# A change to a kernel

A Trainium2 kernel in Tile for eight cores. Each change is traced through the code before it is run; then its result is given, and at the end why.

## The inputs

From the reference program:

~~~python
D_MODEL = 1024
BATCH = 1
SEQ = 256
DEPTH = 1
MOBA_HEAD_DIM = 64
MOBA_HEADS = (D_MODEL // 2) // MOBA_HEAD_DIM
MOBA_WIDTH = MOBA_HEADS * MOBA_HEAD_DIM
MOBA_BLOCK = 256
MOBA_TOPK = 3
Q_BLOCK = 128
GLA_HEADS = 4
GLA_VAL_DIM = (D_MODEL // 2) // GLA_HEADS
GLA_KEY_DIM = GLA_VAL_DIM // 2
GLA_VWIDTH = GLA_HEADS * GLA_VAL_DIM
GLA_KWIDTH = GLA_HEADS * GLA_KEY_DIM
GLA_GATE_RANK = 16
GLA_GATE_TAU = 16.0
GLA_CHUNK = 64
MIX_WIDTH = MOBA_WIDTH + GLA_VWIDTH
IN_COLS = 3 * MOBA_WIDTH + 2 * GLA_KWIDTH + 2 * GLA_VWIDTH + GLA_GATE_RANK
D_FF = 256 * ((8 * D_MODEL // 3 + 255) // 256)
CONV_WIDTH = 3
ROPE_THETA = 10000.0
EPS = 1e-6
kernel_name = "hymba_moba_gla_convglu"
_drawn_inputs = setup_float32
def setup_float32(seed: int = 0) -> dict:
    key = jax.random.key(0)
    ks = jax.random.split(key, 16)
    f32 = jnp.float32
    D, L = D_MODEL, DEPTH
    nrm = lambda k, shape, fan: jax.random.normal(k, shape, f32) * (fan ** -0.5)
    return {
        "x": jax.random.normal(ks[0], (BATCH, SEQ, D), f32),
        "attn_norm_g": 1.0 + 0.02 * jax.random.normal(ks[1], (L, D), f32),
        "w_in": nrm(ks[2], (L, D, IN_COLS), D),
        "w_gate_up": nrm(ks[3], (L, GLA_GATE_RANK, GLA_KWIDTH), GLA_GATE_RANK),
        "b_gate": 0.1 * jax.random.normal(ks[4], (L, GLA_KWIDTH), f32),
        "gla_norm_g": 1.0 + 0.02 * jax.random.normal(ks[5], (L, GLA_HEADS, GLA_VAL_DIM), f32),
        "w_out": nrm(ks[6], (L, MIX_WIDTH, D), MIX_WIDTH),
        "ffn_norm_g": 1.0 + 0.02 * jax.random.normal(ks[7], (L, D), f32),
        "w_ffn_up": nrm(ks[8], (L, D, 2 * D_FF), D),
        "conv_w": nrm(ks[9], (L, CONV_WIDTH, 2 * D_FF), CONV_WIDTH),
        "conv_b": 0.02 * jax.random.normal(ks[10], (L, 2 * D_FF), f32),
        "w_ffn_down": nrm(ks[11], (L, D_FF, D), D_FF),
        "final_norm_g": 1.0 + 0.02 * jax.random.normal(ks[12], (D,), f32),
    }
def setup_float32(seed=0):
    import zlib
    import numpy as np
    out = dict(_drawn_inputs(seed))
    spreads = {}
    factors = {'attn_norm_g': 2.83,
     'b_gate': 3.184,
     'gla_norm_g': 6.462,
     'ffn_norm_g': 4.105,
     'conv_b': 4.192,
     'final_norm_g': 2.892}
    for name, (base, spread) in spreads.items():
        noise = np.random.default_rng([zlib.crc32(name.encode()), seed]).standard_normal(out[name].shape)
        drawn = base * np.exp(spread * noise) if base else spread * noise
        out[name] = __import__('jax').numpy.asarray(drawn.astype(out[name].dtype))
    for name, factor in factors.items():
        out[name] = (out[name] * factor).astype(out[name].dtype)
    return out
def setup_inputs():
    return {k: jnp.asarray(v).astype(jnp.bfloat16) for k, v in setup_float32(0).items()}
~~~

## The kernel

This version passes the check below.

~~~python
import contextlib
import numpy as np
import ml_dtypes
import concourse.bass as bass
from concourse import mybir
BF = mybir.dt.bfloat16
F32 = mybir.dt.float32
AF = mybir.ActivationFunctionType
OP = mybir.AluOpType
AX = mybir.AxisListType
RG = [list(range(8))]
S = 256
EPS = 1e-6
FT = [(0, 128), (128, 128), (256, 96)]
def input_shard_spec():
    ax = ("core_a", "core_b", "hbm")
    return {"w_out": (None, None, ax), "w_ffn_down": (None, ax, None)}
def _consts():
    bf = ml_dtypes.bfloat16
    p = np.arange(128)[:, None]
    n = np.arange(128)[None, :]
    dup = (p % 64 == n % 64).astype(np.float32)
    pos = np.arange(S, dtype=np.float64)[None, :]
    d = np.arange(128)[:, None] % 64
    inv = 1.0 / (10000.0 ** ((d % 32) / 32.0))
    ang = pos * inv
    cs = np.where(p < 64, np.cos(ang), np.where(d < 32, -np.sin(ang), np.sin(ang)))
    sel = [(4 * (p % 16) + q == np.arange(64)[None, :]).astype(np.float32) for q in range(4)]
    j = np.arange(64)[None, :]
    sel += [((p % 16 == j // 4) & (p // 16 == 2 * (j % 4) + c)).astype(np.float32) for c in range(2)]
    k = np.arange(64)
    blk = np.where(k[:, None] // 4 == k[None, :] // 4, 1.0 / 1024, 0.0).astype(np.float32)
    return (np.concatenate([dup, cs], 1).astype(bf),
            np.concatenate(sel, 1).astype(bf), blk)
def kernel(tc, ins, outs):
    nc = tc.nc
    dcs_np, sel_np, blk_np = _consts()
    dcs_d = nc.inline_tensor(dcs_np, name="c_dcs")
    sel_d = nc.inline_tensor(sel_np, name="c_sel")
    blk_d = nc.inline_tensor(blk_np, name="c_blk")
    pe, ve, ac, gp, sy = nc.tensor, nc.vector, nc.scalar, nc.gpsimd, nc.sync
    w_in = ins["w_in"][0].rearrange("(k p) c -> p k c", p=128)
    x_d = ins["x"][0]
    ET = mybir.EngineType
    with tc.sbuf_pool(name="sb", bufs=1) as P, tc.psum_pool(name="ps", bufs=1) as Q, \
            tc.manual_schedule(engines={ET.PE, ET.Activation, ET.DVE, ET.SP, ET.Pool}), contextlib.ExitStack() as stack:
        def sb(shape, dt, name):
            return P.tile(shape, dt, name=name)
        def ps(shape, dt, name, bank):
            return Q.tile(shape, dt, name=name, tag=f"b{bank}")
        xin = [sb([128, 1024], BF, f"x{i}") for i in range(2)]
        prm = sb([8, 128], BF, "prm")
        dcs = sb([128, 384], BF, "dcs")
        wA = sb([128, 8, 16], BF, "wA")
        wB = sb([128, 8, 2, 64], BF, "wB")
        wD = sb([128, 8, 2, 128], BF, "wD")
        wC = sb([128, 8, 4, 64], BF, "wC")
        gup = sb([16, 64], BF, "gup")
        bB = sb([128, 64], BF, "bB")
        gB = sb([128, 64], BF, "gB")
        sy.dma_start(out=xin[0][:], in_=x_d[0:128, :])
        pid = sy.partition_id()
        o64 = pid * 64
        hh = pid // 2
        oth = (hh * 4 + 1 - pid) * 64
        ac.dma_start(out=prm[:], in_=ins["attn_norm_g"][0].rearrange("(k p) -> k p", p=128))
        ac.dma_start(out=xin[1][:], in_=x_d[128:256, :])
        ac.preload_act_table_set("natural_log_exp_and_others")
        sy.dma_start(out=wA[:], in_=w_in[:, :, 3072:3088])
        sy.dma_start(out=wB[:, :, 0, :], in_=w_in[:, :, bass.ds(hh * 64 + 1536, 64)])
        sy.dma_start(out=wB[:, :, 1, :], in_=w_in[:, :, bass.ds(hh * 64 + 1792, 64)])
        sy.dma_start(out=gup[:], in_=ins["w_gate_up"][0][:, bass.ds(hh * 64, 64)])
        sy.dma_start(out=bB[:], in_=ins["b_gate"][0, bass.ds(hh * 64, 64)].partition_broadcast(128))
        sy.dma_start(out=wD[:, :, 1, 0:64], in_=w_in[:, :, bass.ds(o64 + 512, 64)])
        sy.dma_start(out=dcs[:], in_=dcs_d[:])
        sy.dma_start(out=wD[:, :, 0, 0:64], in_=w_in[:, :, bass.ds(o64, 64)])
        sy.dma_start(out=wC[:, :, 0, :], in_=w_in[:, :, bass.ds(o64 + 2560, 64)])
        sy.dma_start(out=wC[:, :, 1, :], in_=w_in[:, :, bass.ds(o64 + 2048, 64)])
        sy.dma_start(out=wC[:, :, 2, :], in_=w_in[:, :, bass.ds(oth + 2048, 64)])
        sy.dma_start(out=wC[:, :, 3, :], in_=w_in[:, :, bass.ds(o64 + 1024, 64)])
        gcol = sb([128, 1], BF, "gcol")
        sy.dma_start(out=gB[:], in_=ins["gla_norm_g"].rearrange("o h d -> o (h d)")[0, bass.ds(o64, 64)].partition_broadcast(128))
        wO = sb([128, 8, 128], BF, "wO")
        wo_d = ins["w_out"][0].rearrange("(s r q) d -> s q r d", s=2, q=64)
        for s in range(2):
            sy.dma_start(out=wO[s * 64:(s + 1) * 64], in_=wo_d[s])
        sy.dma_start(out=gcol[:], in_=ins["ffn_norm_g"].rearrange("o d -> d o")[bass.ds(pid * 128, 128), :])
        cvr = sb([8, 352], BF, "cvr")
        sy.dma_start(out=cvr[0:6, :], in_=ins["conv_w"][0].rearrange("j (h c) -> (j h) c", h=2)[:, bass.ds(pid * 352, 352)])
        sy.dma_start(out=cvr[6:8, :], in_=ins["conv_b"].rearrange("o (h c) -> (o h) c", h=2)[:, bass.ds(pid * 352, 352)])
        wU = [sb([128, 4, 2, 352], BF, f"wU{k}") for k in range(2)]
        wu_d = ins["w_ffn_up"][0].rearrange("(k p) (h c) -> p k h c", p=128, h=2)
        def load_up(k, h):
            sy.dma_start(out=wU[k][:, :, h, :], in_=wu_d[:, k * 4:k * 4 + 4, h, bass.ds(pid * 352, 352)])
        load_up(0, 0)
        load_up(0, 1)
        load_up(1, 0)
        load_up(1, 1)
        wF = sb([128, 3, 1024], BF, "wF")
        wf_d = ins["w_ffn_down"][0]
        sel = sb([128, 384], BF, "sel")
        blk = sb([64, 64], F32, "blk")
        fg = sb([64, 256], BF, "fg")
        dup, cs = dcs[:, 0:128], dcs[:, 128:384]
        one = sb([128, 128], BF, "one")
        ve.memset(one[:], 1.0)
        wrm = sb([128, 512], BF, "wrm")
        ve.memset(wrm[:], 0.0)
        eps = sb([128, 1], F32, "eps")
        ve.memset(eps[:], EPS)
        inv1k = sb([128, 1], BF, "inv1k")
        ve.memset(inv1k[:], 1.0 / 1024)
        lr = sb([16, 256], BF, "lr")
        c18 = sb([128, 192], BF, "c18")
        ve.memset(c18[:], 0.125)
        ident = sb([128, 128], BF, "ident")
        U = sb([128, 128], BF, "U")
        Bm = sb([128, 128], BF, "Bm")
        Dm = sb([128, 128], BF, "Dm")
        mneg = sb([128, 128], BF, "mneg")
        kh = sb([128, 4, 256], BF, "kh")
        msk = sb([128, 2, 192], BF, "msk")
        hs = [sb([128, 2, 258], BF, f"hs{t}") for t in range(3)]
        xsl = sb([128, 2, 128], BF, "xsl")
        cR = sb([128, 256], F32, "cR")
        R = sb([128, 256], F32, "R")
        gp.affine_select(ident[:], one[:], [[1, 128]], OP.is_equal, 0.0, base=0, channel_multiplier=-1)
        gp.affine_select(U[:], one[:], [[1, 128]], OP.is_ge, 0.0, base=0, channel_multiplier=-1)
        gp.affine_select(Bm[:], one[:], [[32, 4], [0, 32]], OP.is_ge, 0.0, base=15, channel_multiplier=-1)
        gp.tensor_tensor(Dm[:], U[:], Bm[:], OP.subtract)
        gp.affine_select(mneg[:], wrm[:, 0:128], [[-1, 128]], OP.is_ge, 1e30, base=0, channel_multiplier=1)
        for h in range(4):
            ve.memset(kh[:, h], 0.0)
        def warm(n, bank):
            w = ps([128, 512], F32, f"wm{nc.next_id()}", bank)
            for _ in range(n):
                pe.matmul(w[:], lhsT=wrm[:, 0:128], rhs=wrm[:], start=True, stop=True)
        warm(4, 5)
        ss = sb([128, 2], F32, "ss")
        rs = sb([128, 2], F32, "rs")
        junk = sb([128, 1024], BF, "junk")
        xR = sb([128, 8, 256], BF, "xR")
        xT = sb([128, 8, 256], BF, "xT")
        wAg = sb([128, 8, 16], BF, "wAg")
        gat = sb([128, 8], F32, "gat")
        pg = ps([128, 8], BF, "pg", 7)
        pxT = [[ps([128, 4, 128], BF, f"pxT{i}{b}", ((0, 1), (3, 4))[i][b]) for b in range(2)] for i in range(2)]
        def gain(eng, out, in_, k0, k1):
            eng.tensor_tensor(out[:, k0:k1], in_[:, k0:k1], gat[:, k0:k1].unsqueeze(2).to_broadcast([128, k1 - k0, out.shape[-1]]), OP.mult)
        pe.transpose(pg[:], prm[0:8, :], ident[0:8, 0:8])
        ve.tensor_copy(gat[:], pg[:])
        for i in range(2):
            for k in range(8):
                pe.transpose(pxT[i][k // 4][:, k % 4, :], xin[i][:, k * 128:(k + 1) * 128], ident[:])
            ac.activation(junk[:], xin[i][:], AF.Square, accum_out=ss[:, i:i + 1])
            for b in range(2):
                ve.tensor_copy(xR[:, 4 * b:4 * b + 4, i * 128:(i + 1) * 128], pxT[i][b][:])
        gain(gp, wAg, wA, 0, 8)
        gain(gp, xT, xR, 6, 8)
        gp.tensor_copy(wD[:, :, 1, 64:96], wD[:, :, 1, 32:64])
        gp.tensor_copy(wD[:, :, 1, 96:128], wD[:, :, 1, 0:32])
        gp.tensor_copy(wD[:, :, 0, 64:96], wD[:, :, 0, 32:64])
        gp.tensor_copy(wD[:, :, 0, 96:128], wD[:, :, 0, 0:32])
        for r in range(2):
            gp.affine_select(msk[:, r, 0:128], c18[:, 0:128], [[64, 4], [1, 32]], OP.is_ge, 0.0, base=32 * r,
                             channel_multiplier=-1)
            gp.affine_select(msk[:, r, 128:192], c18[:, 0:64], [[64, 2], [1, 32]], OP.is_ge, 0.0, base=32 * r,
                             channel_multiplier=-1)
        for t in range(3):
            gp.memset(hs[t][:, :, 0:2], 0.0)
        gain(ve, xT, xR, 0, 3)
        gain(ve, xT, xR, 3, 6)
        lms = sb([128, 2], F32, "lms")
        rs16 = sb([128, 2], BF, "rs16")
        nrs = sb([128, 2], F32, "nrs")
        ac.activation(lms[:], ss[:], AF.Ln, bias=eps[:], scale=1.0 / 1024)
        ac.activation(rs16[:], lms[:], AF.Exp, scale=-0.5)
        ac.activation(rs[:], lms[:], AF.Exp, scale=-0.5)
        R_p = ps([128, 256], F32, "R_p", 7)
        lz = ps([16, 256], F32, "lz", 2)
        def lzm(i, ks):
            for k in ks:
                pe.matmul(lz[:, i * 128:(i + 1) * 128], lhsT=wAg[:, k, :], rhs=xR[:, k, i * 128:(i + 1) * 128],
                          start=(k == 0), stop=(k == 7))
        lzm(0, range(8))
        lzm(1, range(8))
        ac.copy(lr[:], lz[:])
        for i in range(2):
            pe.matmul(R_p[:, i * 128:(i + 1) * 128], lhsT=rs16[:, i:i + 1].to_broadcast([128, 128]), rhs=ident[:], start=True, stop=True)
        qk = [ps([128, 256], F32, f"qk{s}", (2, 4)[s]) for s in range(2)]
        def proj(s, ks):
            for k in ks:
                pe.matmul(qk[s][:], lhsT=wD[:, k, s, :], rhs=xT[:, k, :], start=(k == 0), stop=(k == 7))
        gqk = ps([128, 256], F32, "gqk", 3)
        def gproj(ks):
            for k in ks:
                pe.matmul(gqk[:], lhsT=wB[:, k].rearrange("p s c -> p (s c)"), rhs=xT[:, k, :], start=(k == 0), stop=(k == 7))
        za = sb([128, 2, 64], F32, "za")
        q2 = sb([128, 256], BF, "q2")
        k2 = sb([128, 256], BF, "k2")
        kr = sb([128, 256], BF, "kr")
        ls = sb([128, 2, 2, 64], BF, "ls")
        gqs = sb([128, 256], BF, "gqs")
        rf = sb([128, 4], F32, "rf")
        qx = sb([128, 256], BF, "qx")
        kx = sb([128, 4, 256], BF, "kx")
        qh = sb([128, 256], BF, "qh")
        mx = sb([128, 2], F32, "mx")
        sm = sb([128, 2], F32, "sm")
        pr = sb([128, 384], BF, "pr")
        vn = sb([128, 2, 192], BF, "vn")
        ex = sb([128, 2, 64], F32, "ex")
        gs = sb([128, 2, 64], F32, "gs")
        AT = sb([128, 6, 2, 32], BF, "AT")
        ATf = AT[:].rearrange("p j r t -> p (j r t)")
        osq = sb([128, 2, 128], BF, "osq")
        ors = sb([128, 2], F32, "ors")
        yn = sb([128, 2, 128], BF, "yn")
        yT = sb([128, 256], BF, "yT")
        pt = sb([128, 384], BF, "pt")
        hv = [slice(i * 128, (i + 1) * 128) for i in range(2)]
        Y = sb([128, 8, 256], BF, "Y")
        X1 = sb([128, 8, 256], BF, "X1")
        SSs = [sb([128, 8], F32, f"SS{i}") for i in range(2)]
        xr = sb([128, 2, 128], BF, "xr")
        drs = [sb([128, 1024], BF, f"drecv{a}") for a in range(2)]
        FGs = [sb([64, 8, 256], BF, f"FG{a}") for a in range(2)]
        cc = stack.enter_context(tc.collective(
            replica_groups=RG, shared_outs=[t[:] for t in (Y, X1, *SSs, xr, *drs, *FGs)], sems=18))
        gproj(range(3))
        zn = ps([128, 2, 64], F32, "zn", 0)
        zs = sb([128, 2, 64], F32, "zs")
        for i in range(2):
            pe.matmul(zn[:, i, :], lhsT=lr[:, i * 128:(i + 1) * 128], rhs=gup[:], start=True, stop=True)
        gproj(range(3, 8))
        for i in range(2):
            ve.scalar_tensor_tensor(zs[:, i], zn[:, i], rs[:, i:i + 1], bB[:], OP.mult, OP.add)
        ac.copy(R[:], R_p[:])
        ac.activation(za[:], zs[:], AF.Abs)
        ac.activation(za[:], za[:], AF.Exp, scale=-1.0)
        ac.activation(za[:], za[:], AF.Ln, bias=1.0)
        ve.tensor_tensor(cR[:], cs, R[:], OP.mult)
        ve.tensor_tensor(gqs[:], gqk[:], R[:], OP.mult)
        ve.tensor_scalar(nrs[:], rs[:], -1.0, None, OP.mult)
        ve.tensor_scalar(lms[:], lms[:], -0.5, None, OP.mult)
        proj(1, range(5))
        gd = [ps([128, 256], F32, f"gd{s}", (0, 6)[s]) for s in range(2)]
        for s in (0, 1):
            hs_ = slice(64 * s, 64 * s + 64)
            pe.matmul(gd[s][:], lhsT=dup[hs_, :], rhs=gqs[hs_, :], start=True, stop=True)
        proj(1, range(5, 8))
        for i in range(2):
            ve.scalar_tensor_tensor(ls[:, i], zs[:, i].unsqueeze(1).to_broadcast([128, 2, 64]), 0.0,
                                    za[:, i].unsqueeze(1).to_broadcast([128, 2, 64]), OP.min, OP.subtract)
        ve.tensor_tensor(k2[:], qk[1][:], cR[:], OP.mult)
        G = ps([128, 2, 256], F32, "G", 1)
        l0, l1 = [ls[:, i].rearrange("p c d -> p (c d)") for i in range(2)]
        pe.matmul(G[:, 0, 0:128], lhsT=l0, rhs=U[:], start=True, stop=True)
        pe.matmul(G[:, 0, 128:256], lhsT=l0, rhs=one[:], start=True, stop=False)
        pe.matmul(G[:, 0, 128:256], lhsT=l1, rhs=U[:], start=False, stop=True)
        pe.matmul(G[:, 1, 0:128], lhsT=l0, rhs=Dm[:], start=True, stop=True)
        pe.matmul(G[:, 1, 128:256], lhsT=l1, rhs=Dm[:], start=True, stop=True)
        proj(0, range(4))
        kd = ps([128, 256], F32, "kd", 5)
        pe.matmul(kd[:], lhsT=dup, rhs=k2[:], start=True, stop=True)
        proj(0, range(4, 8))
        G4 = G[:, 0].rearrange("p (j r t) -> p j r t", j=4, r=2)
        for r in range(2):
            lo = slice(64 * r, 64 * r + 64)
            ac.activation(rf[lo, :], G4[lo, :, r, 15], AF.Copy, scale=1.0 / 16)
        ac.activation(qx[:], G[:, 1], AF.Exp, scale=1.0 / 16)
        def kexp(j):
            n = 64 * (j + 1)
            ac.activation(kx[:, j, 0:n], G[:, 0, 0:n], AF.Exp, bias=rf[:, j:j + 1], scale=-1.0 / 16)
        def khat(j):
            n = 64 * (j + 1)
            ve.tensor_tensor(kh[:, j, 0:n], gd[1][:, 0:n], kx[:, j, 0:n], OP.mult)
        sc = [ps([128, 128 * (i + 1)], F32, f"sc{i}", (4, 2)[i]) for i in range(2)]
        def smax(i):
            ve.tensor_reduce(mx[:, i:i + 1], sc[i][:], AX.X, OP.min)
        def sexp(i):
            ac.activation(pr[:, 128 * i:128 * (2 * i + 1)], sc[i][:], AF.Exp, bias=mx[:, i:i + 1], scale=-1.0,
                          accum_out=sm[:, i:i + 1])
        vr_p = [ps([128, 256], F32, f"vr_p{i}", (7, 0)[i]) for i in range(2)]
        def vproj(i, ks=range(8), cols=slice(0, 256)):
            for k in ks:
                pe.matmul(vr_p[i][:, cols], lhsT=xT[:, k, i * 128:(i + 1) * 128],
                          rhs=wC[:, k].rearrange("p s c -> p (s c)")[:, cols], start=(k == 0), stop=(k == 7))
        pA = [ps([128, 192], F32, f"pA{r}", (3, 5)[r]) for r in range(2)]
        def gscore(jc):
            for j, c in jc:
                for r in range(2):
                    lo = slice(64 * r, 64 * r + 64)
                    b = 2 * j + r
                    pe.matmul(pA[r][:, c * 32:(c + 1) * 32], lhsT=kh[lo, j, 128 * (c // 4):128 * (c // 4) + 128],
                              rhs=qh[lo, b * 32:(b + 1) * 32], start=True, stop=True)
        def amask(c0, c1):
            for r in range(2):
                ve.tensor_tensor(AT[:, c0:c1, r, :], pA[r][:, c0 * 32:c1 * 32].rearrange("p (j t) -> p j t", t=32),
                                 msk[:, r, c0 * 32:c1 * 32].rearrange("p (j t) -> p j t", t=32), OP.mult)
        def gateexp(i):
            ac.activation(ex[:, i], vr_p[i][:, 0:64], AF.Exp, scale=nrs[:, i:i + 1])
        def gates(i):
            ve.tensor_tensor(gs[:, i], vr_p[i][:, 0:64], gB[:], OP.mult)
        def vals(i):
            ac.activation(vn[:, i], vr_p[i][:, 64:256], AF.Copy, scale=rs[:, i:i + 1])
        def gmul(i):
            gp.tensor_tensor(gs[:, i], gs[:, i], ex[:, i], OP.mult)
        oy = [ps([128, (192, 128)[i]], F32, f"oy{i}", (1, 7)[i]) for i in range(2)]
        def osquare(i):
            ac.activation(osq[:, i], oy[i][:, 0:128], AF.Square, accum_out=ors[:, i:i + 1])
        def ors_ln(i):
            ac.activation(ors[:, i:i + 1], ors[:, i:i + 1], AF.Ln, bias=eps[:], scale=1.0 / 128)
        def ors_exp(i):
            ac.activation(ors[:, i:i + 1], ors[:, i:i + 1], AF.Exp, bias=lms[:, i:i + 1], scale=-0.5)
        def gatelog(i):
            ac.activation(ex[:, i], ex[:, i], AF.Ln, bias=1.0)
        def gatesig(i):
            ac.activation(ex[:, i], ex[:, i], AF.Exp, scale=-1.0)
        def ynat(i):
            ve.scalar_tensor_tensor(yn[:, i, 64:128], oy[i][:, 0:64], ors[:, i:i + 1], gs[:, i], OP.mult, OP.mult)
        def ymoba(i):
            ve.tensor_scalar(yn[:, i, 0:64], oy[i][:, 128:192], sm[:, i:i + 1], None, OP.mult)
        kexp(0)
        kexp(1)
        ac.copy(kr[:], kd[:])
        ve.tensor_tensor(qh[:], gd[0][:], qx[:], OP.mult)
        khat(0)
        khat(1)
        ve.scalar_tensor_tensor(q2[:], qk[0][:], -0.125, cR[:], OP.mult, OP.mult)
        kexp(2)
        kexp(3)
        khat(2)
        vproj(0, range(8), slice(0, 192))
        gscore(((0, 0), (1, 1)))
        vproj(0, range(8), slice(192, 256))
        amask(0, 2)
        khat(3)
        pe.matmul(sc[0][:], lhsT=ident[:], rhs=mneg[:], start=True, stop=False)
        pe.matmul(sc[0][:], lhsT=q2[:, 0:128], rhs=kr[:, 0:128], start=False, stop=True)
        pe.matmul(sc[1][:, 128:256], lhsT=ident[:], rhs=mneg[:], start=True, stop=False)
        pe.matmul(sc[1][:, 128:256], lhsT=q2[:, 128:256], rhs=kr[:, 128:256], start=False, stop=True)
        pe.matmul(sc[1][:, 0:128], lhsT=q2[:, 128:256], rhs=kr[:, 0:128], start=True, stop=True)
        gscore(((2, 2), (2, 4), (3, 3), (3, 5)))
        vals(0)
        gateexp(0)
        smax(0)
        smax(1)
        sexp(0)
        gatelog(0)
        vproj(1, range(2))
        pe.matmul(oy[0][:, 0:128], lhsT=ATf[:, 0:128], rhs=vn[:, 0, 0:128], start=True, stop=True)
        vproj(1, range(2, 4))
        pt_p = ps([128, 128], BF, "pt_p", 6)
        pt_q = ps([128, 256], BF, "pt_q", 4)
        pe.transpose(pt_p[:], pr[:, 0:128], ident[:])
        vproj(1, range(4, 8))
        osquare(0)
        amask(2, 6)
        gates(0)
        ve.tensor_copy(pt[:, 0:128], pt_p[:])
        ve.reciprocal(sm[:, 0:1], sm[:, 0:1])
        ors_ln(0)
        gatesig(0)
        ors_exp(0)
        ve.tensor_tensor(gs[:, 0], gs[:, 0], ex[:, 0], OP.mult)
        ac.activation(vn[:, 1, 0:128], vr_p[1][:, 64:192], AF.Copy, scale=rs[:, 1:2])
        sexp(1)
        gateexp(1)
        pe.matmul(oy[0][:, 128:192], lhsT=pt[:, 0:128], rhs=vn[:, 0, 128:192], start=True, stop=True)
        ymoba(0)
        ynat(0)
        pe.matmul(oy[1][:], lhsT=ATf[:, 128:256], rhs=vn[:, 0, 0:128], start=True, stop=False)
        pe.matmul(oy[1][:], lhsT=ATf[:, 256:384], rhs=vn[:, 1, 0:128], start=False, stop=True)
        yTp = ps([128, 256], BF, "yTp", 6)
        qv = [slice(q * 64, (q + 1) * 64) for q in range(4)]
        x1p = [ps([128, 64], F32, f"x1p{q}", (5, 1, 3)[q]) for q in range(3)]
        gpid = gp.partition_id()
        for i in range(2):
            gp.tensor_copy(xsl[:, i, :], xin[i][:, bass.ds(gpid * 128, 128)])
        pe.transpose(yTp[:, hv[0]], yn[:, 0], ident[:])
        for b in (1, 2):
            pe.transpose(pt_q[:, (b - 1) * 128:b * 128], pr[:, b * 128:(b + 1) * 128], ident[:])
        osquare(1)
        ve.tensor_copy(yT[:, hv[0]], yTp[:, hv[0]])
        gates(1)
        ve.tensor_copy(pt[:, 128:384], pt_q[:])
        ve.tensor_scalar(vn[:, 1, 128:192], vr_p[1][:, 192:256], rs[:, 1:2], None, OP.mult)
        gatelog(1)
        ors_ln(1)
        gatesig(1)
        ors_exp(1)
        warm(1, 2)
        om1 = ps([128, 64], F32, "om1", 0)
        pe.matmul(om1[:], lhsT=pt[:, 128:256], rhs=vn[:, 0, 128:192], start=True, stop=False)
        pe.matmul(om1[:], lhsT=pt[:, 256:384], rhs=vn[:, 1, 128:192], start=False, stop=True)
        ve.reciprocal(sm[:, 1:2], sm[:, 1:2])
        ve.tensor_tensor(gs[:, 1], gs[:, 1], ex[:, 1], OP.mult)
        ac.activation(yn[:, 1, 0:64], om1[:], AF.Copy, scale=sm[:, 1:2])
        ynat(1)
        warm(2, 2)
        for q in range(3):
            pe.matmul(x1p[q][:], lhsT=xsl[:, q // 2, :], rhs=ident[:, qv[q % 2]], start=True, stop=False)
        pe.transpose(yTp[:, hv[1]], yn[:, 1], ident[:])
        ve.tensor_copy(yT[:, hv[1]], yTp[:, hv[1]])
        ac.preload_act_table_set("abs_reciprocal_sqrt_and_small")
        gcf = sb([128, 1], F32, "gcf")
        def send(i, out, in_, **kw):
            n = cc.remote_dma_broadcast_einops(out, in_, remote_sem=cc.sems[i], **kw)
            cc.wait_inc(cc.sems[i], n, acquire=[out])
        for q in range(4):
            send((0, 9, 16, 17)[q], Y[:, :, qv[q]], yT[:, qv[q]], repeat="R p f -> S p R f")
        ve.tensor_copy(gcf[:], gcol[:])
        x1g = sb([128, 256], BF, "x1g")
        sqs = sb([128, 256], BF, "sqs")
        x1o = sb([128, 2, 8, 16], BF, "x1o")
        x1n = sb([128, 2, 128], BF, "x1n")
        ssp = ps([128, 2], F32, "ssp", 4)
        sso = [sb([128, 1], F32, f"sso{i}") for i in range(2)]
        def rowsq(i):
            pe.matmul(ssp[:, i:i + 1], lhsT=sqs[:, hv[i]], rhs=inv1k[:], start=True, stop=True)
            ve.tensor_copy(sso[i][:], ssp[:, i:i + 1])
        def outproj(q):
            for r in range(8):
                pe.matmul(x1p[q][:], lhsT=wO[:, r, :], rhs=Y[:, r, qv[q]], start=False, stop=(r == 7))
        def x1out(q):
            ve.tensor_scalar(x1g[:, qv[q]], x1p[q][:], gcf[:], None, OP.mult)
            ac.activation(sqs[:, qv[q]], x1p[q][:], AF.Square)
        def x1own(q):
            ac.copy(x1o[:, :, 2 * q:2 * q + 2, :], x1p[q][:].rearrange("p (s a t) -> p a s t", a=2, t=16))
        for q in range(2):
            outproj(q)
            x1out(q)
        x1p.append(ps([128, 64], F32, "x1p3", 6))
        pe.matmul(x1p[3][:], lhsT=xsl[:, 1, :], rhs=ident[:, qv[1]], start=True, stop=False)
        cvT = sb([128, 3, 8], F32, "cvT")
        cvp = ps([128, 3, 8], BF, "cvp", 7)
        for t, (c0, cn) in enumerate(FT):
            pe.transpose(cvp[0:cn, t, :], cvr[:, c0:c0 + cn], ident[0:8, 0:8])
        ve.tensor_copy(cvT[:, 0:2, :], cvp[:, 0:2, :])
        ve.tensor_copy(cvT[0:96, 2, :], cvp[0:96, 2, :])
        def cv(t, j, h):
            cn = FT[t][1]
            return cvT[0:cn, t, j * 2 + h:j * 2 + h + 1]
        dg = [None] + [sb([FT[t][1], 2, 3, FT[t][1]], BF, f"dg{t}") for t in (1, 2)]
        def diag(t, j):
            cn = FT[t][1]
            ve.tensor_scalar(dg[t][:, 0, j, :], ident[0:cn, 0:cn], cv(t, j, 0), None, OP.mult)
        for j in range(3):
            diag(1, j)
        warm(1, 2)
        outproj(2)
        x1out(2)
        x1own(0)
        x1own(1)
        outproj(3)
        rowsq(0)
        x1out(3)
        x1own(2)
        x1own(3)
        for i, sl in ((1, slice(0, 64)), (10, slice(64, 128)), (3, None), (2, hv[1])):
            if sl is None:
                send(i, SSs[0][:].unsqueeze(2), sso[0][:], repeat="R p f -> S p R f")
            else:
                send(i, X1[:, :, sl], x1g[:, sl], repeat="R p f -> S p R f")
        hT = [sb([128, 256], BF, f"hT{t}") for t in range(3)]
        hps = [[ps([128, 2, 128], F32, f"hp{t}{b}", (t, 6 - t)[b]) for b in range(2)] for t in range(2)]
        hp2 = [ps([128, 256], F32, f"hp2{h}", (2, 0)[h]) for h in range(2)]
        def hreg(t, h, lo, n):
            cn = FT[t][1]
            return hp2[h][0:cn, lo:lo + n] if t == 2 else hps[t][lo // 128][:, h, lo % 128:lo % 128 + n]
        def up(t, lo, n, hs_=(0, 1), ks=range(8)):
            c0, cn = FT[t]
            for h in hs_:
                for k in ks:
                    pe.matmul(hreg(t, h, lo, n), lhsT=wU[k // 4][:, k % 4, h, c0:c0 + cn], rhs=X1[:, k, lo:lo + n],
                              start=(k == 0), stop=(k == 7))
        up(0, 0, 64)
        up(0, 64, 64)
        tot = [sb([128, 1], F32, f"tot{i}") for i in range(2)]
        def rsum(i):
            ve.tensor_reduce(tot[i][:], SSs[i][:], AX.X, OP.add)
        rsum(0)
        rowsq(1)
        send(12, SSs[1][:].unsqueeze(2), sso[1][:], repeat="R p f -> S p R f")
        xnp = ps([128, 2, 128], BF, "xnp", 3)
        for a in range(2):
            pe.transpose(xnp[:, a, :], x1o[:, a].rearrange("p s t -> p (s t)"), ident[:])
        ac.copy(x1n[:], xnp[:])
        send(4, xr[:], x1n[:], rearrange="R (S t) a d -> S (R t) a d", sizes=dict(t=16))
        ve.memset(wF[0:1, :, 0:1], 0.0)
        for h in range(2):
            for j in range(3):
                ve.tensor_scalar(dg[2][:, h, j, :], ident[0:96, 0:96], cv(2, j, h), None, OP.mult)
        for t, (c0, cn) in enumerate(FT):
            sy.dma_start(out=wF[0:cn, t, :], in_=wf_d[c0:c0 + cn, :])
        sy.dma_start(out=sel[:], in_=sel_d[:])
        sy.dma_start(out=blk[:], in_=blk_d[:])
        sy.dma_start(out=fg[:], in_=ins["final_norm_g"].rearrange("(q j) -> q j", q=4).partition_broadcast(16))
        tot16 = [sb([128, 1], BF, f"tot16{i}") for i in range(2)]
        rbp = ps([128, 256], F32, "rbp", 7)
        rb = sb([128, 256], F32, "rb")
        def rstd(i):
            ac.activation(tot16[i][:], tot[i][:], AF.Abs_reciprocal_sqrt, bias=eps[:])
        def rbc(i):
            pe.matmul(rbp[:, hv[i]], lhsT=tot16[i][:].to_broadcast([128, 128]), rhs=ident[:], start=True, stop=True)
            ve.tensor_copy(rb[:, hv[i]], rbp[:, hv[i]])
        def scale(t, hs_, lo, n):
            cn = FT[t][1]
            if t == 2:
                ve.tensor_tensor(hs[t][0:cn, hs_, 2:258], hreg(t, hs_, 0, 256), rb[0:cn, :], OP.mult)
                return
            ve.tensor_tensor(hs[t][0:cn, hs_, 2 + lo:2 + lo + n], hreg(t, hs_, lo, n),
                             rb[0:cn, lo:lo + n].unsqueeze(1).to_broadcast([cn, 2, n]), OP.mult)
        gts = [sb([128, 256], BF, f"gt{t}") for t in range(3)]
        def silu(t, g, vbias):
            cn = FT[t][1]
            ac.activation(gts[t][0:cn, :], g, AF.Silu, bias=cv(t, 3, 0) if vbias else 0.0)
        def gate(t, v):
            cn = FT[t][1]
            v4, g4 = [y.rearrange("p (s a t) -> p s a t", a=2, t=16) for y in (v, gts[t][0:cn, :])]
            o4 = hT[t][0:cn, :].rearrange("p (a s t) -> p s a t", a=2, t=16)
            if t < 2:
                ve.tensor_tensor(o4, v4, g4, OP.mult)
            else:
                for a in range(2):
                    ve.scalar_tensor_tensor(o4[:, :, a, :], v4[:, :, a, :], cv(t, 3, 1), g4[:, :, a, :], OP.add, OP.mult)
        both = slice(0, 2)
        rstd(0)
        up(1, 0, 128, (0,))
        up(1, 0, 128, (1,), range(6))
        rbc(0)
        up(1, 0, 128, (1,), range(6, 8))
        rsum(1)
        rstd(1)
        scale(0, both, 0, 128)
        ac.preload_act_table_set("silu_and_others")
        up(0, 128, 128, (0,))
        up(0, 128, 128, (1,))
        scale(1, both, 0, 128)
        rbc(1)
        scale(0, both, 128, 128)
        up(1, 128, 128)
        up(2, 0, 256)
        cg = sb([128, 256], BF, "cg")
        cw = [sb([128, 3, 256], BF, f"cw{t}") for t in range(2)]
        def taps(t, js=(2, 1, 0)):
            for j in js:
                if j == 2:
                    ac.activation(cw[t][:, j, :], hs[t][:, 1, j:j + 256], AF.Identity, bias=cv(t, 3, 1), scale=cv(t, j, 1))
                else:
                    ac.activation(cw[t][:, j, :], hs[t][:, 1, j:j + 256], AF.Copy, scale=cv(t, j, 1))
        def tapsum(t, js=(1, 0)):
            for j in js:
                ve.tensor_tensor(cw[t][:, 2, :], cw[t][:, 2, :], cw[t][:, j, :], OP.add)
        ve.tensor_scalar(cg[:], hs[0][:, 0, 2:258], cv(0, 2, 0), cv(0, 3, 0), OP.mult, OP.add)
        ve.scalar_tensor_tensor(cg[:], hs[0][:, 0, 1:257], cv(0, 1, 0), cg[:], OP.mult, OP.add)
        scale(1, both, 128, 128)
        ve.scalar_tensor_tensor(cg[:], hs[0][:, 0, 0:256], cv(0, 0, 0), cg[:], OP.mult, OP.add)
        taps(0)
        taps(1, (2,))
        silu(0, cg[:], False)
        taps(1, (1, 0))
        tapsum(0, (1,))
        scale(2, 0, 0, 256)
        tapsum(0, (0,))
        gate(0, cw[0][:, 2, :])
        scale(2, 1, 0, 256)
        hc1 = ps([128, 256], F32, "hc1", 7)
        hc2 = [ps([96, 256], F32, f"hc2{h}", 1 + h) for h in range(2)]
        def conv_pe(t, hs_):
            for h in hs_:
                for j in range(3):
                    pe.matmul((hc1 if t == 1 else hc2[h])[:], lhsT=dg[t][:, h, j, :], rhs=hs[t][0:FT[t][1], h, j:j + 256], start=(j == 0), stop=(j == 2))
        dps = [[[None, None], [None, None]], [[None, None], [None, None]]]
        DB = (((3, 4), (5, 6)), ((0, 7), (1, 2)))
        def down(t, a, hs_=(0, 1)):
            cn = FT[t][1]
            for h in hs_:
                for e in range(2):
                    if t == 0:
                        dps[a][h][e] = ps([128, 256], F32, f"dp{a}{h}{e}", DB[a][h][e])
                    pe.matmul(dps[a][h][e][:], lhsT=hT[t][0:cn, a * 128:(a + 1) * 128],
                              rhs=wF[0:cn, t, h * 512 + e * 256:h * 512 + e * 256 + 256], start=(t == 0), stop=(t == 2))
        conv_pe(1, (0,))
        conv_pe(2, (0,))
        down(0, 0)
        conv_pe(2, (1,))
        down(0, 1, (0,))
        tapsum(1)
        silu(1, hc1[:], True)
        gate(1, cw[1][:, 2, :])
        silu(2, hc2[0][:], True)
        ac.preload_act_table_set("abs_reciprocal_sqrt_and_small")
        gate(2, hc2[1][:])
        for t, a, h in ((1, 0, 0), (1, 0, 1), (1, 1, 0), (2, 0, 0), (2, 0, 1), (2, 1, 0), (0, 1, 1), (1, 1, 1), (2, 1, 1)):
            down(t, a, (h,))
        od = outs[0][0].rearrange("(s a t) (q j) -> a (t q) s j", s=8, a=2, q=4)
        for a in range(2):
            ds_ = sb([128, 1024], BF, f"dsend{a}")
            for h in range(2):
                ve.tensor_copy(ds_[:, h * 512:h * 512 + 256], dps[a][h][0][:])
                ac.copy(ds_[:, h * 512 + 256:h * 512 + 512], dps[a][h][1][:])
                hs_ = slice(h * 512, h * 512 + 512)
                send(((5, 14), (6, 13))[a][h], drs[a][:, hs_], ds_[:, hs_], rearrange="R (S t) d -> S (R t) d", sizes=dict(t=16))
        fin = [ps([64, 256], F32, f"fin{a}", (3, 5)[a]) for a in range(2)]
        def resid(a):
            for c in range(2):
                pe.matmul(fin[a][:, c * 128:(c + 1) * 128], lhsT=sel[:, 256 + c * 64:320 + c * 64], rhs=xr[:, a, :],
                          start=(c == 0), stop=False)
        resid(0)
        fs = [sb([64, 1], F32, f"fs{a}") for a in range(2)]
        fr = [sb([64, 1], F32, f"fr{a}") for a in range(2)]
        ft = [ps([64, 1], F32, f"ft{a}", (4, 6)[a]) for a in range(2)]
        fj = [sb([64, 256], BF, f"fj{a}") for a in range(2)]
        fo = [sb([64, 256], BF, f"fo{a}") for a in range(2)]
        fw = [sb([64, 256], BF, f"fw{a}") for a in range(2)]
        def fsum(a, qs):
            for q in qs:
                pe.matmul(fin[a][:], lhsT=sel[:, q * 64:(q + 1) * 64], rhs=drs[a][:, q * 256:(q + 1) * 256], start=False, stop=(q == 3))
        def fsq(a):
            ac.activation(fj[a][:], fin[a][:], AF.Square, accum_out=fs[a][:])
        def fmean(a):
            pe.matmul(ft[a][:], lhsT=blk[:], rhs=fs[a][:], start=True, stop=True)
        def frstd(a):
            ac.activation(fr[a][:], ft[a][:], AF.Abs_reciprocal_sqrt, bias=eps[0:64])
        fsum(0, range(2))
        resid(1)
        fsum(0, range(2, 4))
        fsq(0)
        ve.tensor_tensor(fw[0][:], fin[0][:], fg[:], OP.mult)
        fsum(1, range(2))
        fmean(0)
        fsum(1, range(2, 4))
        frstd(0)
        ve.tensor_scalar(fo[0][:], fw[0][:], fr[0][:], None, OP.mult)
        fsq(1)
        ve.tensor_tensor(fw[1][:], fin[1][:], fg[:], OP.mult)
        fmean(1)
        frstd(1)
        ve.tensor_scalar(fo[1][:], fw[1][:], fr[1][:], None, OP.mult)
        for a, i, p0, p1, q in ((0, 7, 0, 32, sy), (0, 15, 32, 64, ac), (1, 8, 0, 32, sy), (1, 11, 32, 64, ac)):
            send(i, FGs[a][p0:p1], fo[a][p0:p1], repeat="R p f -> S p R f")
            q.dma_start(out=od[a, p0:p1], in_=FGs[a][p0:p1])
~~~

## The check

Each version is built for the chip and then run in the instruction-level simulator with its race detector on. The run must end, and the outputs must be finite and agree with the reference within bounds. A version can fail by a data race, a semaphore race, a deadlock, NaN or inf, wrong values, a read of memory that it has not written, or a refusal by the build. The simulator fills memory that was never written with NaN and refuses most reads of bytes that still belong to an earlier tile. Tile gives a tile its slot at its first write; tiles of one tag take their slots in the order in which the code first writes them, while other ready work may be reordered; a deadlock over slots is found when the kernel is built. The race detector takes semaphore waits and drains, with what follows from them, as order. Queue order serves between TensorE's matmuls and transposes, except in the row-tile case below; on another engine it does not order a compute instruction's write after an earlier compute instruction's read, whatever the distance. It also counts as data races, when nothing orders them, two engines on one PSUM bank and 32-partition quadrant, reads included; two matmuls from different row tiles of one tiling mode into one bank and quadrant; and two Pool instructions in which different Q7 cores both read or both write the same 16 partitions, the cores being counted from each operand's start partition. A wait on an engine's compute instruction covers its earlier compute instructions. Most reads of SBUF or PSUM bytes last written under another tensor's name are refused, padding included.

## Change 1, to the kernel above

~~~diff
--- before.py
+++ after.py
@@ -142,7 +142,7 @@
         xR = sb([128, 8, 256], BF, "xR")
         xT = sb([128, 8, 256], BF, "xT")
         wAg = sb([128, 8, 16], BF, "wAg")
-        gat = sb([128, 8], F32, "gat")
+        gat = sb([128, 8], BF, "gat")
         pg = ps([128, 8], BF, "pg", 7)
         pxT = [[ps([128, 4, 128], BF, f"pxT{i}{b}", ((0, 1), (3, 4))[i][b]) for b in range(2)] for i in range(2)]
         def gain(eng, out, in_, k0, k1):
@@ -169,7 +169,6 @@
         for t in range(3):
             gp.memset(hs[t][:, :, 0:2], 0.0)
         gain(ve, xT, xR, 0, 3)
-        gain(ve, xT, xR, 3, 6)
         lms = sb([128, 2], F32, "lms")
         rs16 = sb([128, 2], BF, "rs16")
         nrs = sb([128, 2], F32, "nrs")
@@ -227,14 +226,16 @@
         FGs = [sb([64, 8, 256], BF, f"FG{a}") for a in range(2)]
         cc = stack.enter_context(tc.collective(
             replica_groups=RG, shared_outs=[t[:] for t in (Y, X1, *SSs, xr, *drs, *FGs)], sems=18))
-        gproj(range(3))
+        gproj(range(1))
         zn = ps([128, 2, 64], F32, "zn", 0)
         zs = sb([128, 2, 64], F32, "zs")
         for i in range(2):
             pe.matmul(zn[:, i, :], lhsT=lr[:, i * 128:(i + 1) * 128], rhs=gup[:], start=True, stop=True)
+        gproj(range(1, 3))
         gproj(range(3, 8))
         for i in range(2):
             ve.scalar_tensor_tensor(zs[:, i], zn[:, i], rs[:, i:i + 1], bB[:], OP.mult, OP.add)
+        gain(ve, xT, xR, 3, 6)
         ac.copy(R[:], R_p[:])
         ac.activation(za[:], zs[:], AF.Abs)
         ac.activation(za[:], za[:], AF.Exp, scale=-1.0)
~~~

### Trace

1. Hunks in order.
 - `gat` changes from F32 to BF, same shape [128, 8] and same name.
 - `gain(ve, xT, xR, 3, 6)` leaves its place after `gain(ve, xT, xR, 0, 3)`; it wrote xT slices 3 to 5 on the vector engine.
 - `gproj(range(3))` becomes `gproj(range(1))`, the two `zn` matmuls follow (bank 0), then `gproj(range(1, 3))` and `gproj(range(3, 8))` (gqk, bank 3).
 - The moved `gain` now stands after the two `zs` instructions and before `cR`, with the same indices.

2. `gat` values. The writer is `ve.tensor_copy(gat[:], pg[:])`, where `pg` is a BF tile filled by `pe.transpose(pg[:], prm[0:8, :], ident[0:8, 0:8])` from BF `prm`. Does a BF `gat` round anything? The gains are already bf16 when loaded, and the F32 copy only widened them. The products into `xT` and `wAg` are the same numbers.

3. `gat` operands and space. Readers are `gain(gp, wAg, ...)`, `gain(gp, xT, xR, 6, 8)` and two vector gains, each taking `gat[:, k0:k1].unsqueeze(2).to_broadcast(...)`. Column offsets 0, 3 and 6 land at bytes 0, 6 and 12, all element-aligned, which is the SBUF page's rule in the Trainium skill. The write goes to SBUF, so the 4-byte rule for PSUM writes does not apply; the PSUM source is read at bf16 as before. A row goes from 32 bytes to 16, so space cannot run out. A BF pair is already legal on the Pool engine in `gp.tensor_tensor(Dm[:], U[:], Bm[:], ...)`.

4. Can the vector and tensor engines now wait on each other? All engines are listed in `manual_schedule`, so written order is taken per queue. PE: lzm(0), lzm(1), R_p, gproj k=0, zn 0, zn 1, gproj k=1, 2, then k=3..7. DVE: gain 0-3, zs 0, zs 1, gain 3-6, cR, gqs.
 - k=0 needs xT[0], from gain 0-3: done before zs.
 - zn needs `lr`, copied on ACT from `lz`, which needs `wAg` (Pool) and `xR`. None needs gain 3-6.
 - zs needs zn, `rs` (ACT, earlier) and `bB` (DMA). zn precedes k=3 on PE.
 - k=3 needs gain 3-6, which needs only zs retired; k=6, 7 need the Pool gain.
 - gqs needs k=7, and stands behind gain 3-6 on DVE.
 The graph has no loop.

5. ACT side of that chain. `ac.copy(R[:], R_p[:])` reads a finished R_p; `za` waits on zs. `cR` waits on R. Nothing on ACT feeding zs sits behind a reader of xT[3..5].

6. First reads of xT[3..5]. The readers are gproj k=3..5, then proj(1), proj(0) and vproj, all written after the moved gain. Each is therefore a plain read-after-write for Tile to wait on. xT has no earlier write in slices 3..5, so a missed wait would show as NaN. The line `gain(ve, xT, xR, 3, 6)` is traced after the `gproj(range(3, 8))` call in the diff, which needs an exact look.7. Correction to steps 4 and 6: both placed gain 3-6 ahead of gproj k=3 as if it were the producer. In the new text the order is `gproj(range(1, 3))`, `gproj(range(3, 8))`, the two `zs` instructions, and only then `gain(ve, xT, xR, 3, 6)`. Tile derives dependences from the order in which instructions are traced, through the access history. When gproj k=3 is traced, xT[:, 3, :] has no writer, so there is no wait to emit. The later gain is recorded as a write after gproj's read, and is held until PE has finished with it.

8. Following gproj with that order: k=0, 1, 2 read columns written by gain 0-3; k=3, 4, 5 read `rhs=xT[:, k, :]` never written by anything; k=6, 7 read the Pool gain's columns. xT's slot was taken at its first write (the Pool gain of 6..8), so the address is valid, but 3 × 256 bf16 elements per partition are still fill. Nothing else writes xT under that name. The read happens on every schedule, since the gain waits on it.

9. Remaining places. Bank order is unchanged: bank 3 is pxT10, gqk, pA0; bank 0 is pxT00, zn, gd0. The zn matmuls write bank 0 and their starts clear only that bank, so standing between gqk's matmuls they do not disturb its accumulation in bank 3. proj and vproj come after the gain and would read good data.

10. Weighing. The `gat` type change is harmless, and no cycle or bank fault exists. The certain fault is the matmul at k=3 reading xT[:, 3, :] before its only writer in written order. It is forecast to be met as a read of never-written memory; the same bytes seen as NaN in gqk would be the consequence.

Verdict before the run: it reads memory that it has not written, or goes out of bounds (chance of passing: 3 in 100).

### Result

The version read memory that it had not written, or went out of bounds.

~~~text
concourse.bass_interp.WorkerFailure: Worker process crashed during simulation: 1 (exit code 1), 2 (exit code 1), 3 (exit code 1), 4 (exit code 1), 5 (exit code 1), 6 (exit code 1), 7 (exit code 1), 8 (exit code 1)
Worker 1 raised RuntimeError: Attempt to read data for sbuf tensor xT_195 (id: 49) accessed memory that's uninitialized
(The other workers' errors are in this exception's `raised`, and on stderr.)
~~~

## Trying a fix

Steps 7 and 8 found this fault. The message's `xT_195` is the tile `xT`, read at k = 3 by `gproj(range(3, 8))`; its id 49 adds nothing. That call must follow the moved gain, which keeps the early `zn` and `zs` the change wanted.

~~~diff
--- before.py
+++ after.py
@@ -233,8 +233,8 @@
             pe.matmul(zn[:, i, :], lhsT=lr[:, i * 128:(i + 1) * 128], rhs=gup[:], start=True, stop=True)
         gproj(range(1, 3))
-        gproj(range(3, 8))
         for i in range(2):
             ve.scalar_tensor_tensor(zs[:, i], zn[:, i], rs[:, i:i + 1], bB[:], OP.mult, OP.add)
         gain(ve, xT, xR, 3, 6)
+        gproj(range(3, 8))
         ac.copy(R[:], R_p[:])
         ac.activation(za[:], zs[:], AF.Abs)
~~~

The matmuls at k = 3 to 5 are now traced after the gain that writes their slices, so they wait for it. That gain follows `zs`, which needs only `zn`, already ahead on the tensor queue, so no cycle forms. Bank 3 keeps one accumulation group with its start at k = 0 and stop at k = 7, and banks 0 and 7 see no new overlap. The bf16 `gat` holds exact copies. A hidden second fault is the small remaining risk. Chance of passing: 95 in 100.

The patched version passed the check.

The run confirms the patched version under the check; it was not run on a chip. The patch cures the fault and keeps `zn` and `zs` early. By queue order k = 6 and 7 also wait for a gain they do not read. The forecast's "`zs`, which needs only `zn`" is false: `zs` also reads `rs` and `bB`, both issued earlier. No run tested the BF `gat` alone.

## Why change 1 failed

Dependences follow the order in which the code issues instructions: a read issued before a slice's only writer gets no wait, and the later write is held behind that read.

In the original kernel that gain stood before `gproj(range(3))`, so every matmul of `gproj` was issued after it.

A chip would be harmed as well (not run): the tensor engine would stream whatever SBUF held in three of the eight slices into `gqk`.

The trace in hindsight. The forecast was right. Steps 7 and 8 decided it.

Step 4 is false where it says "k=3 needs gain 3-6, which needs only zs retired": as written, k = 3 does not wait for gain 3-6, and gain 3-6 must wait for the matmuls at k = 3 to 5. Its "zn precedes k=3 on PE" is true, and so is its finding of no loop. Step 6 is false in "all written after the moved gain": only proj and vproj follow it, so "a plain read-after-write" is false for gproj too. Step 7 corrects both. Step 6's "a missed wait would show as NaN" is not what the run met either: it stopped at the read of unwritten memory.

The recounts hold: bytes 0, 6 and 12 for the `gat` offsets, 32 bytes down to 16, and 3 × 256 unwritten elements per partition. The patched version keeps the BF `gat` and its column offsets and passed, so the check accepts them together with the moved lines.

To carry over. When a producer is moved down past other code in a Tile kernel, list the readers of exactly the slices it writes and confirm in the new text that each one that needs the new value stands after it; such a reader left above gets no wait for that producer and reads unwritten memory, or the old value where an earlier write exists.
